# A change to a kernel

A Trainium2 kernel in raw Bass. Each change is traced through the code before it is run; then its result is given, and at the end why.

## The inputs

From the reference program:

~~~python
D_MODEL = 1024
BATCH = 1
SEQ = 1024
DEPTH = 2
DEC_BATCH = 1
DEC_SEQ = 64
PAST_LEN = 128
CHUNK = 64
D_CONV = D_MODEL
CONV_W = 3
RET_HEADS = 4
RET_DK = D_MODEL // 8
RET_DV = D_MODEL // 4
D_QK = RET_HEADS * RET_DK
D_RV = RET_HEADS * RET_DV
IN_SIZES = (D_CONV, D_CONV, D_CONV, D_CONV, D_QK, D_QK, D_RV, D_RV, D_MODEL, D_MODEL)
D_IN = sum(IN_SIZES)
ROPE_BASE = 10000.0
EPS = 1e-6
kernel_name = "gated_shortconv_retention_stream_step"
_drawn_inputs = setup_inputs
def setup_inputs(seed: int = 0) -> dict:
    key = jax.random.key(seed)
    ks = jax.random.split(key, 12)
    f32 = jnp.float32
    x_prompt = jax.random.normal(ks[0], (BATCH, SEQ, D_MODEL), f32)
    x_sample = jax.random.normal(ks[1], (DEC_BATCH, DEC_SEQ, D_MODEL), f32)
    state_conv = jax.random.normal(ks[2], (DEPTH, DEC_BATCH, CONV_W - 1, D_CONV), f32)
    state_ret = 0.5 * jax.random.normal(ks[3], (DEPTH, DEC_BATCH, RET_HEADS, RET_DK, RET_DV), f32)
    norm_g = 1.0 + 0.02 * jax.random.normal(ks[4], (DEPTH, D_MODEL), f32)
    w_in = jax.random.normal(ks[5], (DEPTH, D_MODEL, D_IN), f32) * D_MODEL ** -0.5
    conv_w = jax.random.normal(ks[6], (DEPTH, CONV_W, D_CONV), f32) * CONV_W ** -0.5
    w_a = jax.random.normal(ks[7], (DEPTH, D_CONV, D_MODEL), f32) * D_CONV ** -0.5
    w_r = jax.random.normal(ks[8], (DEPTH, D_RV, D_MODEL), f32) * D_RV ** -0.5
    w_o = jax.random.normal(ks[9], (DEPTH, D_MODEL, D_MODEL), f32) * D_MODEL ** -0.5
    final_g = 1.0 + 0.02 * jax.random.normal(ks[10], (D_MODEL,), f32)
    return {"x_prompt": x_prompt, "x_sample": x_sample, "state_conv": state_conv,
            "state_ret": state_ret, "norm_g": norm_g, "w_in": w_in, "conv_w": conv_w,
            "w_a": w_a, "w_r": w_r, "w_o": w_o, "final_g": final_g}
def setup_inputs(seed=0):
    import zlib
    import numpy as np
    out = dict(_drawn_inputs(seed))
    spreads = {}
    factors = {}
    for name, (base, spread) in spreads.items():
        noise = np.random.default_rng([zlib.crc32(name.encode()), seed]).standard_normal(out[name].shape)
        drawn = base * np.exp(spread * noise) if base else spread * noise
        out[name] = __import__('jax').numpy.asarray(drawn.astype(out[name].dtype))
    for name, factor in factors.items():
        out[name] = (out[name] * factor).astype(out[name].dtype)
    return out
~~~

## The kernel

This version passes the check below. Parts that the changes do not touch are left out, as marked.

~~~python
import concourse.bass as bass
from concourse import mybir
from contextlib import ExitStack
F32 = mybir.dt.float32
F32R = mybir.dt.float32r
ALU = mybir.AluOpType
ACT = mybir.ActivationFunctionType
ds = bass.ds
P = 128
D = 1024
KT = D // P
SEQ, DEC, PAST = 1024, 64, 128
LAYERS = 2
HEADS, DK, DV = 4, 128, 256
CHUNK = 128
NCH = SEQ // CHUNK
GAP = SEQ
SAMP = SEQ + 2
TAIL = SAMP + DEC
COLS = TAIL + 2
BANK = 512
THIRD = COLS // 3
EPS = 1e-6
OPEN = 1
HC, B_, C_, ZA, Q_, K_, V_, ZR, GA, GR = 0, 1024, 2048, 3072, 4096, 4608, 5120, 6144, 7168, 8192
WL = 96
UL = 120
BL = 52
W_GR, W_A, W_AG, W_O = 32, 40, 72, 88
U_GR, U_A, U_AG, U_O = 56, 64, 96, 112
MASK, KDEC, KDECS, OA_, OB_, G128, G64 = 0, 128, 129, 130, 131, 132, 133
NHC = 134
PG, PW, PF, PS = 0, 16, 64, 72
NPAR = 104
def build(nc, x_prompt, x_sample, state_conv, state_ret, norm_g, w_in, conv_w, w_a, w_r, w_o, final_g,
          rope_c, head_c, ident_c, y_prompt, y_sample, conv_p, ret_p, conv_s, ret_s, x_keep):
    with ExitStack() as ctx:
# ... lines 38 to 40 left out
        def place(name, shape, dtype, offset=None):
            n = 4
            for s in shape[1:]:
                n *= s
            if dtype == mybir.dt.bfloat16:
                n //= 2
            if offset is None:
                offset = at[0]
                at[0] += (n + 31) // 32 * 32
            return nc.alloc_sbuf_tensor_at(name, shape, dtype, offset=base + offset), (offset + n + 31) // 32 * 32
        TILE = COLS * 4
        act_hi, _ = place("act_hi", [P, KT, COLS], F32R)
        act_lo, _ = place("act_lo", [P, KT, COLS], F32R)
        y_rows, _ = place("y_rows", [P, 2, D], F32, offset=0)
        r_at = at[0]
        r, _ = place("r", [P, KT, COLS], F32)
        x_rows, _ = place("x_rows", [P, NCH, D], F32, offset=r_at)
        yT, _ = place("yT", [P, KT, COLS], F32, offset=r_at)
        area = at[0]
        at[0] += 2 * KT * TILE
        x, _ = place("x", [P, KT, COLS], F32, offset=area)
        prod_hi, e = place("prod_hi", [P, KT, COLS], F32R, offset=area)
        prod_lo, _ = place("prod_lo", [P, KT, COLS], F32R, offset=e)
        o_hi, e = place("o_hi", [P, 2, COLS], F32R, offset=area)
        o_lo, e = place("o_lo", [P, 2, COLS], F32R, offset=e)
        qT, e = place("qT", [P, COLS], F32, offset=e)
        kT, _ = place("kT", [P, COLS], F32, offset=e)
        S, e = place("S", [P, NCH + 2, DV], F32, offset=e)
        V, e = place("V", [P, NCH + 1, DV], F32, offset=e)
        K, e = place("K", [P, NCH + 1, DK], F32, offset=e)
        Pr, e = place("Pr", [P, NCH + 1, CHUNK], F32, offset=e)
        zs, e = place("zs", [P, 2, COLS], F32, offset=e)
# ... lines 73 to 80 left out
        w_hi = [place(f"w_hi{s}", [P, D], F32R)[0] for s in range(2)]
        w_lo = [place(f"w_lo{s}", [P, D], F32R)[0] for s in range(2)]
        T0, _ = place("T0", [P, COLS], F32)
        t1_at = at[0]
        U, _ = place("U", [P, COLS + 4], F32)
        par_rows, _ = place("par_rows", [P, P], F32, offset=t1_at + 64)
        T1 = U[:, 2:2 + COLS]
        ident, _ = place("ident", [P, P + 2], F32)
        ones, _ = place("ones", [P, P], F32)
        par, _ = place("par", [P, NPAR], F32)
        hc, _ = place("hc", [P, NHC], F32)
        conv_keep, _ = place("conv_keep", [P, 2, 2, KT], F32)
        sums, _ = place("sums", [P, 9], F32)
        means, _ = place("means", [P, 9], F32)
        power, _ = place("power", [P, 9], F32)
        rstds, _ = place("rstds", [P, 9], F32)
        neg_half, _ = place("neg_half", [P, 9], F32)
        zero, _ = place("zero", [P, 1], F32)
        assert at[0] <= nc.sbuf_usable_end - base, (at[0], nc.sbuf_usable_end - base)
        I = ident[:, 2:2 + P]
        ps = ctx.enter_context(nc.psum_tensor("ps", [P, 8, BANK], F32))
        psf = ps[:, :, :].rearrange("p b n -> p (b n)")
        def slot(s):
            return ps[:, 3 * s:3 * s + 3, 0:THIRD]
        def cols(a):
            return a.rearrange("p (c n) -> p c n", c=3)
        small = psf[:, 6 * BANK:8 * BANK]
        small_k = small.rearrange("p (c n) -> p c n", n=CHUNK)
        small_v = small.rearrange("p (c n) -> p c n", n=DV)
        k_s = ps[0:DEC, 6, 0:DK]
        v_s = ps[0:DEC, 6, DK:DK + DV]
        score_s = ps[0:DEC, 7, 0:DEC]
        o_s = ps[:, 6, 0:2 * DEC].rearrange("p (v n) -> p v n", v=2)
        T1s = T1[:, 0:2 * DEC].rearrange("p (v n) -> p v n", v=2)
        def sem(name):
            return ctx.enter_context(nc.semaphore(name))
# ... lines 117 to 127 left out
        weights_split = sem("weights_split")
        weights_started = sem("weights_started")
        unit_done = sem("unit_done")
        slot_read = [sem(f"slot_read{s}") for s in range(2)]
        small_done = sem("small_done")
        small_read = sem("small_read")
        ssq_cleared = sem("ssq_cleared")
        squared = sem("squared")
        ssq_added = sem("ssq_added")
        norm_summed = sem("norm_summed")
        mean_ready = sem("mean_ready")
        norm_power = sem("norm_power")
        diag_ready = sem("diag_ready")
        rstd_spread = sem("rstd_spread")
        normed = sem("normed")
        h_hi_ready = sem("h_hi_ready")
        h_ready = sem("h_ready")
        x_stored = sem("x_stored")
        x_loaded = [sem(f"x_loaded{g}") for g in range(4)]
        rope_loaded = sem("rope_loaded")
        head_loaded = sem("head_loaded")
        state_loaded = sem("state_loaded")
# ... lines 150 to 152 left out
        roped = sem("roped")
        z_gate = sem("z_gate")
# ... lines 155 to 161 left out
        o_hi_ready = sem("o_hi_ready")
        o_split = sem("o_split")
        r_cleared = sem("r_cleared")
        r_gated = sem("r_gated")
# ... lines 166 to 181 left out
        block = ctx.enter_context(nc.Block())
        def chunk_cols(c):
            return (c * CHUNK, CHUNK) if c < NCH else (SAMP, DEC)
# ... lines 185 to 192 stand in the diff
            for c in range(NCH):
                sp.dma_start(x_rows[:, c, :], x_prompt[0, c * P:(c + 1) * P, :]).then_inc(rows_loaded[c], 16)
            sp.dma_start(T0[0:DEC, 0:D], x_sample[0]).then_inc(rows_loaded[NCH], 16)
            def load(n, s, src, shape_k, first=False):
                if not first:
                    sp.wait_ge(weights_split, n - 1)
                sp.dma_start(w_raw[s][:, :].rearrange("p (k n) -> p k n", k=shape_k), src).then_inc(weights_loaded[s], 16)
            def w_in_at(l, col):
                return w_in[l, :, ds(col, P)].rearrange("(k p) n -> p k n", p=P)
            def w_r_at(l, h, half):
                return w_r[l, ds(h * DV, DV), half * 512:half * 512 + 512].rearrange("(k p) n -> p k n", p=P)
# ... lines 204 to 218 stand in the diff
                    for g in range(4):
                        sp.dma_start(x_keep[:, 2 * g:2 * g + 2, :], x[:, 2 * g:2 * g + 2, :]).then_inc(x_stored, 16)
                sp.wait_ge(x_stored, 64 * (l + 1))
                sp.wait_ge(h_ready, KT * (l + 1))
                sp.dma_start(rope[:, :, :], rope_c.rearrange("a p n -> p a n")).then_inc(rope_loaded, 16)
# ... lines 224 to 232 stand in the diff
                    for j, part in enumerate((HC, C_, B_, ZA)):
                        load(l * WL + W_A + m * 4 + j, j % 2, w_in_at(l, part + m * P), KT)
# ... lines 235 to 244 left out
                with nc.allow_non_contiguous_dma(reason="two rows of 1024 from feature-major columns"):
                    for row in range(2):
                        sp.dma_start(conv_p[l, 0, row].rearrange("(k p) -> p k", p=P), conv_keep[:, 0, row, :]).then_inc(conv_stored, 16)
                        sp.dma_start(conv_s[l, 0, row].rearrange("(k p) -> p k", p=P), conv_keep[:, 1, row, :]).then_inc(conv_stored, 16)
                with sp.Fori(1, KT // 2) as i:
# ... lines 250 to 255 stand in the diff
                        sp.dma_start(x_keep[:, 2 * g:2 * g + 2, :], x[:, 2 * g:2 * g + 2, :]).then_inc(x_stored, 16)
            for c in range(NCH + 1):
# ... lines 258 to 267 left out
        def _(pool):
# ... lines 269 to 285 left out
            def o_pow(i, rows, c0, n):
                pool.wait_ge(o_mean, i + 1)
                nc.gpsimd.tensor_tensor(power[0:rows, c0:c0 + n], means[0:rows, c0:c0 + n],
                                        neg_half[0:rows, c0:c0 + n], ALU.pow).then_inc(o_power, 1)
            def head(l, h):
                wb, _, _ = head_bases(l, h)
                w2 = l * (WL // 2) + (0 if isinstance(h, int) else h * 4 - 1)
                first = isinstance(h, int)
# ... lines 294 to 305 stand in the diff
                split(l * WL, l * (WL // 2), 0)
                split(l * WL + 1, l * (WL // 2), 1, l * UL)
# ... lines 308 to 317 left out
        def _(act):
# ... lines 319 to 334 left out
            act.wait_ge(x_cols_act, 5)
            act.wait_ge(x_cols_dve, 4)
# ... lines 337 to 348 stand in the diff
                    act.wait_ge(small_done, b + 1)
                act.wait_ge(small_read, bb + OPEN)
# ... lines 351 to 353 left out
                def swap(j, scale):
                    unit(j)
# ... lines 356 to 387 stand in the diff
                    batch(b0 + B_OA + g)
# ... lines 389 to 402 stand in the diff
                    nc.scalar.activation(act_hi[:, m, :], (T0[:, :], T1)[m % 2], ACT.Copy).then_inc(h_hi_ready, 1)
                act.wait_ge(x_stored, l * 64 + 64)
                act.wait_ge(h_ready, l * KT + KT)
# ... lines 406 to 414 stand in the diff
                        nc.scalar.activation(cols((T0[:, :], T1)[j]), slot(j), ACT.Sigmoid).then_inc(slot_read[j], 1)
                act.wait_ge(r_gated, l * KT + KT + OPEN)
                act.wait_ge(states_stored, (l + 1) * (32 * HEADS) + OPEN)
                with act.Fori(0, KT) as m:
                    t = l * KT + m
                    u2 = l * (UL // 2) + U_A // 2 + m * 2
# ... lines 421 to 438 left out
                for m in range(KT):
                    act.wait_ge(merged, l * KT + m + 1 + OPEN)
                    nc.scalar.activation(act_hi[:, m, :], r[:, m, :], ACT.Copy).then_inc(m_hi_ready, 1)
                with act.Fori(0, KT // 2) as i:
                    for j in range(2):
                        act.wait_ge(slot_read[j], l * (UL // 2) + U_O // 2 + i + 1 + OPEN)
                        square(l * KT + KT, i * 2 + j)
            for c in range(0, NCH + 1, 1):
                act.wait_ge(y_turned, c + 1)
                if c >= 2:
                    act.wait_ge(y_stored[c % 2], 16 * (c // 2))
                rows = P if c < NCH else DEC
                nc.scalar.activation(y_rows[0:rows, c % 2, :], psf[0:rows, 3 * BANK * (c % 2):3 * BANK * (c % 2) + D], ACT.Copy).then_inc(y_read, 1)
        @block.vector
        def _(dve):
            V_ = nc.vector
# ... lines 455 to 472 left out
            def norm_scale(k):
                dve.wait_ge(norm_summed, k + 1)
                V_.tensor_scalar(means[:, 0:NCH], ps[:, 3, 0:NCH], 1.0 / D, EPS, ALU.mult, ALU.add)
                V_.tensor_scalar(means[0:DEC, 8:9], ps[0:DEC, 3, 8:9], 1.0 / D, EPS, ALU.mult, ALU.add).then_inc(mean_ready, 1)
                dve.wait_ge(norm_power, k + 1)
                V_.tensor_tensor(T0[:, 0:SEQ].rearrange("p (c n) -> p c n", n=P), I[:, None, :].to_broadcast([P, NCH, P]),
# ... lines 479 to 489 stand in the diff
                    dve.wait_ge(small_done, b + 1)
                def rotate(j, out, scale):
                    unit(j)
                    dve.wait_ge(swapped, n * 2 + j + 1)
                    V_.tensor_tensor(T0[:, :], T0[:, :], rope[:, 1, :], ALU.mult).then_inc(swapped_sin, 1)
# ... lines 495 to 508 stand in the diff
                        i = V_.tensor_copy(S[:, 0, :], small_v[:, 0, :])
                    else:
                        i = V_.scalar_tensor_tensor(S[:, c, :], S[:, c - 1, :], hc[:, G128:G128 + 1], small_v[:, c % 4, :], ALU.mult, ALU.add)
                    i.then_inc(small_read if last else scanned, 1)
                def normalise(k, rows, c0, nch, src):
                    dve.wait_ge(o_squared, n * 3 + k + 1)
                    V_.tensor_scalar(means[0:rows, c0:c0 + nch], sums[0:rows, c0:c0 + nch], hc[0:rows, OA_:OA_ + 1], EPS, ALU.mult, ALU.add).then_inc(o_mean, 1)
                    dve.wait_ge(o_power, n * 3 + k + 1)
                    V_.tensor_scalar(rstds[0:rows, c0:c0 + nch], power[0:rows, c0:c0 + nch], hc[0:rows, OB_:OB_ + 1], None, ALU.mult).then_inc(o_rstd, 1)
# ... lines 518 to 577 stand in the diff
                def normal_tile(m):
                    V_.scalar_tensor_tensor((T0[:, :], T1)[m % 2], x[:, m, :], par[:, ds(l * KT + m + PG, 1)], rstd_cols, ALU.mult, ALU.mult).then_inc(normed, 1)
                normal_tile(0)
                for m in range(KT):
                    if m + 1 < KT:
                        if m:
                            dve.wait_ge(h_ready, l * KT + m)
# ... lines 585 to 589 left out
                for half in (o_hi, o_lo):
                    V_.memset(half[:, :, GAP:SAMP].bitcast(F32), 0.0)
                    V_.memset(half[:, :, TAIL:COLS].bitcast(F32), 0.0).then_inc(r_cleared, 1)
# ... lines 593 to 609 stand in the diff
                        V_.tensor_tensor(rm, rm, (T0[:, :], T1)[j], ALU.mult).then_inc(r_gated, 1)
                with dve.Fori(0, KT) as m:
                    t = l * KT + m
                    u2 = l * (UL // 2) + U_A // 2 + m * 2
# ... lines 614 to 655 left out
                for g in range(4):
                    dve.wait_ge(x_loaded[g], l * 16 + 16)
                    for j in range(2):
                        m = 2 * g + j
                        dve.wait_ge(unit_done, l * UL + U_O + m + 1 + OPEN)
                        V_.tensor_tensor(cols(x[:, m, :]), slot(j), cols(x[:, m, :]), ALU.add).then_inc(slot_read[j], 1)
                        add_squares(l + 1, m)
            norm_scale(LAYERS)
            dve.wait_ge(rstd_spread, LAYERS + 1)
            for m in range(KT):
                V_.scalar_tensor_tensor(yT[:, m, :], x[:, m, :], par[:, PF + m:PF + m + 1], rstd_cols, ALU.mult, ALU.mult).then_inc(normed, 1)
        @block.tensor
        def _(pe):
            mm = nc.tensor.matmul
            pe.sem_inc(weights_started, OPEN)
            pe.sem_inc(unit_done, OPEN)
            pe.wait_ge(consts_loaded, 80)
            nc.tensor.transpose(ps[:, 6, 0:NPAR], par_rows[0:NPAR, :], I[0:NPAR, 0:NPAR]).then_inc(params_turned, 1)
            for c in range(NCH + 1):
# ... lines 675 to 677 left out
                _, n = chunk_cols(c)
                src = x_rows[:, c, :] if c < NCH else T0[0:DEC, 0:D]
# ... lines 680 to 683 left out
            def norm_sums(k):
# ... lines 685 to 689 left out
                i.then_inc(norm_summed, 1)
                pe.wait_ge(diag_ready, k + 1)
# ... lines 692 to 807 stand in the diff
                    for j in range(4):
                        unit(l * WL + W_A + m * 4 + j, l * (UL // 2) + U_A // 2 + m * 2 + j // 2, j % 2)
# ... lines 810 to 813 left out
                for j in range(2):
                    unit(l * WL + W_O + j, l * (UL // 2) + U_O // 2, j,
                         ready=(lambda k: pe.wait_ge(m_split, l * KT + k + 1)) if j == 0 else None)
# ... lines 817 to 833 left out
    half = DK // 2
# ... lines 835 to 857 left out
def kernel(**inputs):
# ... lines 859 to 864 left out
    for name in _INS:
        a = _np.ascontiguousarray(inputs[name])
        arrays[f"in_{name}_dram"] = a
        args.append(nc.dram_tensor(f"in_{name}_dram", a.shape, _mybir.dt.from_np(a.dtype), kind="ExternalInput").ap())
    for name, a in shape_constants(_np).items():
        arrays[name] = a
        args.append(nc.dram_tensor(name, a.shape, _mybir.dt.from_np(a.dtype), kind="ExternalInput").ap())
# ... lines 872 to 877 left out
~~~

## The check

Each version is built for the chip and then run in the instruction-level simulator with its race detector on. The run must end, and the outputs must be finite and agree with the reference within bounds. A version can fail by a data race, a semaphore race, a deadlock, NaN or inf, wrong values, a read of memory that it has not written, or a refusal by the build. The simulator fills memory that was never written with NaN and refuses most reads of bytes that still belong to an earlier tile.

## Change 1, to the kernel above

~~~diff
--- before.py
+++ after.py
@@ -185,8 +185,8 @@
         def head_bases(l, h):
             if isinstance(h, int) and h == 0:
                 return l * WL, l * (UL // 2), l * BL
-            return l * WL + h * 8 - 2, l * (UL // 2) + h * 7 - 4, l * BL + h * 13 - 2
-        B_KT, B_SC, B_V0, B_V1, B_X, B_KVA, B_KVB, B_S, B_OA, B_OB, B_OS = range(11)
+            return l * WL + h * 8 - 2, l * (UL // 2) + h * 7 - 4, l * BL + h * 13 - 3
+        B_KT, B_SC, B_V0, B_V1, B_X, B_KVA, B_KVB, B_S, B_OA, B_OB = range(10)
         @block.sync
         def _(sp):
             sp.sem_inc(conv_stored, OPEN)
@@ -204,15 +204,16 @@
             def loads_head(l, h, j0=0):
                 wb, _, _ = head_bases(l, h)
                 order = [K_ + h * DK, Q_ + h * DK, V_ + h * DV, V_ + h * DV + P, ZR + h * DV, ZR + h * DV + P]
+                first = isinstance(h, int)
+                if not first:
+                    order[2:2] = [None, None]
                 for j, col in enumerate(order):
-                    if j >= j0:
-                        load(wb + j, j % 2, w_in_at(l, col), KT)
-                if not (isinstance(h, int) and h == 0):
-                    for half in range(2):
-                        load(wb + 6 + half, half, w_r_at(l, h - 1, half), 2)
+                    if j < j0:
+                        continue
+                    load(wb + j, j % 2, w_r_at(l, h - 1, j - 2) if col is None else w_in_at(l, col), 2 if col is None else KT)
+            for j, col in enumerate((K_, Q_)):
+                load(j, j, w_in_at(0, col), KT, first=True)
             for l in range(LAYERS):
-                for j, col in enumerate((K_, Q_)):
-                    load(l * WL + j, j, w_in_at(l, col), KT, first=l == 0)
                 if l == 0:
                     sp.wait_ge(x_cols_act, 5)
                     sp.wait_ge(x_cols_dve, 4)
@@ -224,9 +225,11 @@
                 loads_head(l, 0, j0=2)
                 with sp.Fori(1, HEADS) as h:
                     loads_head(l, h)
+                for j in range(2):
+                    load(l * WL + W_GR - 2 + j, j, w_in_at(l, GR + j * P), KT)
                 for half in range(2):
-                    load(l * WL + W_GR - 2 + half, half, w_r_at(l, HEADS - 1, half), 2)
-                with sp.Fori(0, KT // 2) as i:
+                    load(l * WL + W_GR + half, half, w_r_at(l, HEADS - 1, half), 2)
+                with sp.Fori(1, KT // 2) as i:
                     for j in range(2):
                         load(l * WL + W_GR + i * 2 + j, j, w_in_at(l, GR + i * (2 * P) + j * P), KT)
                 with sp.Fori(0, KT) as m:
@@ -250,6 +253,8 @@
                     for j in range(2):
                         load(l * WL + W_O + i * 2 + j, j, w_o[l, :, ds(i * (2 * P) + j * P, P)].rearrange("(k p) n -> p k n", p=P), KT)
                 if l < LAYERS - 1:
+                    for j, col in enumerate((K_, Q_)):
+                        load((l + 1) * WL + j, j, w_in_at(l + 1, col), KT)
                     for g in range(4):
                         sp.wait_ge(slot_read[0], l * (UL // 2) + U_O // 2 + g + 1 + OPEN)
                         sp.wait_ge(slot_read[1], l * (UL // 2) + U_O // 2 + g + 1 + OPEN)
@@ -294,12 +299,9 @@
                 n3 = (l * HEADS + h) * 3
                 for j in range(2 if first else 1, 6 if first else 8):
                     split(wb + j, w2 + j // 2, j % 2)
-                if not first:
-                    o_pow(n3, DEC, 8, 1)
                 last = 6 if first else 8
                 split(wb + last, w2 + last // 2, 0)
-                if first:
-                    o_pow(n3, DEC, 8, 1)
+                o_pow(n3, DEC, 8, 1)
                 o_pow(n3 + 1, P, 0, 4)
                 o_pow(n3 + 2, P, 4, 4)
             with pool.Fori(0, LAYERS) as l:
@@ -337,12 +339,18 @@
             act.wait_ge(gaps_set, 2)
             with act.Fori(0, KT) as m:
                 square(0, m)
+            def output_high(b):
+                act.wait_ge(small_read, b + 1 + OPEN)
+                nc.scalar.activation(o_hi[:, :, SAMP:TAIL], T1s, ACT.Copy).then_inc(o_hi_ready, 1)
+                for v in range(2):
+                    act.wait_ge(small_read, b + v + 2 + OPEN)
+                    nc.scalar.activation(o_hi[:, v, 0:SEQ], T1[:, 0:SEQ], ACT.Copy).then_inc(o_hi_ready, 1)
             def head(l, h):
                 _, u2, bb = head_bases(l, h)
                 first = isinstance(h, int)
                 n = l * HEADS + h
-                w2 = u2
-                b0 = bb if first else bb + 2
+                b0 = bb if first else bb + 3
+                uv = 2 if first else 10
                 def unit(j):
                     act.wait_ge(unit_done, u2 * 2 + j + 1 + OPEN)
                 def batch(b):
@@ -356,32 +364,27 @@
                     act.wait_ge(roped, n * 2 + j + OPEN)
                     nc.scalar.activation(T0[0:64, :].rearrange("p (c n) -> p c n", c=3), slot(j)[64:128], ACT.Copy, scale=scale)
                     nc.scalar.activation(T0[64:128, :].rearrange("p (c n) -> p c n", c=3), slot(j)[0:64], ACT.Copy, scale=scale).then_inc(swapped, 1)
-                def o_high(hn, v, b):
-                    act.wait_ge(small_read, b + 1 + OPEN)
-                    nc.scalar.activation(o_hi[:, v, 0:SEQ], T1[:, 0:SEQ], ACT.Copy).then_inc(o_hi_ready, 1)
+                if not first:
+                    output_high(bb)
                 swap(0, DK ** -0.5)
-                if not first:
-                    o_high(n - 1, 0, bb)
                 swap(1, 1.0)
-                if not first:
-                    o_high(n - 1, 1, bb + 1)
-                unit(2)
-                act.wait_ge(roped, n * 2 + 2 + OPEN)
-                nc.scalar.activation(cols(T0[:, :]), slot(0), ACT.Copy).then_inc(slot_read[0], 1)
                 batch(b0 + B_KT)
                 act.wait_ge(head_loaded, n * 16 + 16)
                 nc.scalar.activation(K[:, 0:NCH, :], small_k, ACT.Identity, scale=hc[:, KDEC:KDEC + 1]).then_inc(small_read, 1)
-                unit(3)
-                act.wait_ge(o_split, n * 3 + OPEN)
-                nc.scalar.activation(cols(T1), slot(1), ACT.Copy).then_inc(slot_read[1], 1)
-                for v in range(2):
-                    unit(4 + v)
-                    nc.scalar.activation(cols(zs[:, v, :]), slot(v), ACT.Sigmoid).then_inc(z_gate, 1)
+                for v, t in enumerate((T0[:, :], T1)):
+                    unit(uv + v)
+                    if v == 0:
+                        act.wait_ge(roped, n * 2 + 2 + OPEN)
+                    else:
+                        act.wait_ge(o_split, n * 3 + OPEN)
+                    nc.scalar.activation(cols(t), slot(v), ACT.Copy).then_inc(slot_read[v], 1)
                     batch(b0 + B_V0 + v)
                     nc.scalar.activation(V[:, 0:NCH, v * P:(v + 1) * P], small_k, ACT.Copy).then_inc(small_read, 1)
                 batch(b0 + B_X)
                 nc.scalar.activation(K[0:DEC, NCH, :], k_s, ACT.Identity, scale=hc[0:DEC, KDECS:KDECS + 1])
                 nc.scalar.activation(V[0:DEC, NCH, :], v_s, ACT.Copy).then_inc(sample_copied, 1)
+                unit(uv + 2)
+                nc.scalar.activation(cols(zs[:, 0, :]), slot(0), ACT.Sigmoid).then_inc(z_gate, 1)
                 batch(b0 + B_S)
                 nc.scalar.activation(junk[0][0:DEC, :], small_v[0:DEC, 2, :], ACT.Square, accum_out=sums[0:DEC, 8:9]).then_inc(o_squared, 1)
                 for g in range(2):
@@ -389,14 +392,12 @@
                     for c in range(4):
                         i = nc.scalar.activation(junk[c][:, :], small_v[:, c, :], ACT.Square, accum_out=sums[:, 4 * g + c:4 * g + c + 1])
                     i.then_inc(o_squared, 1)
-                act.wait_ge(small_read, b0 + B_OS + 1 + OPEN)
-                nc.scalar.activation(o_hi[:, :, SAMP:TAIL], T1s, ACT.Copy).then_inc(o_hi_ready, 1)
+                    if g == 0:
+                        unit(uv + 3)
+                        nc.scalar.activation(cols(zs[:, 1, :]), slot(1), ACT.Sigmoid).then_inc(z_gate, 1)
                 act.wait_ge(sample_state, n + 1)
                 act.dma_start(ret_p[ds(l, 1), 0, ds(h, 1)].rearrange("a b p n -> (a b p) n"), S[:, NCH - 1, :]).then_inc(states_stored, 16)
                 act.dma_start(ret_s[ds(l, 1), 0, ds(h, 1)].rearrange("a b p n -> (a b p) n"), S[:, NCH, :]).then_inc(states_stored, 16)
-            def o_high_last(l, v):
-                act.wait_ge(small_read, l * BL + BL - 2 + v + 1 + OPEN)
-                nc.scalar.activation(o_hi[:, v, 0:SEQ], T1[:, 0:SEQ], ACT.Copy).then_inc(o_hi_ready, 1)
             with act.Fori(0, LAYERS) as l:
                 for m in range(KT):
                     act.wait_ge(normed, l * KT + m + 1)
@@ -406,9 +407,12 @@
                 head(l, 0)
                 with act.Fori(1, HEADS) as h:
                     head(l, h)
-                for v in range(2):
-                    o_high_last(l, v)
-                with act.Fori(0, KT // 2) as i:
+                output_high(l * BL + BL - 3)
+                for j in range(2):
+                    act.wait_ge(unit_done, l * UL + U_GR - 8 + j + 1 + OPEN)
+                    act.wait_ge(o_split, (l * HEADS + HEADS) * 3 + OPEN)
+                    nc.scalar.activation(cols((T0[:, :], T1)[j]), slot(j), ACT.Sigmoid).then_inc(slot_read[j], 1)
+                with act.Fori(1, KT // 2) as i:
                     for j in range(2):
                         act.wait_ge(unit_done, l * UL + U_GR + i * 2 + j + 1 + OPEN)
                         act.wait_ge(r_gated, l * KT + i * 2 + j + OPEN)
@@ -479,11 +483,23 @@
                                  power[:, 0:NCH, None].to_broadcast([P, NCH, P]), ALU.mult)
                 V_.tensor_scalar(T0[0:DEC, GAP:COLS], ident[0:DEC, 0:DEC + 4], power[0:DEC, 8:9], None, ALU.mult).then_inc(diag_ready, 1)
             rstd_cols = psf[:, 3 * BANK:3 * BANK + COLS]
+            def gated_output(hn, b):
+                dve.wait_ge(small_done, b + 1)
+                V_.tensor_tensor(T1s, o_s, zs[:, :, SAMP:TAIL], ALU.mult).then_inc(small_read, 1)
+                dve.wait_ge(o_hi_ready, hn * 3 + 1)
+                V_.tensor_tensor(o_lo[:, :, SAMP:TAIL], T1s, o_hi[:, :, SAMP:TAIL].bitcast(F32), ALU.subtract).then_inc(o_split, 1)
+                for v in range(2):
+                    dve.wait_ge(small_done, b + v + 2)
+                    dve.wait_ge(o_split, hn * 3 + v + 1 + OPEN)
+                    V_.tensor_tensor(T1[:, 0:SEQ], small, zs[:, v, 0:SEQ], ALU.mult).then_inc(small_read, 1)
+                    dve.wait_ge(o_hi_ready, hn * 3 + v + 2)
+                    V_.tensor_tensor(o_lo[:, v, 0:SEQ], T1[:, 0:SEQ], o_hi[:, v, 0:SEQ].bitcast(F32), ALU.subtract).then_inc(o_split, 1)
             def head(l, h):
                 _, u2, bb = head_bases(l, h)
                 first = isinstance(h, int)
                 n = l * HEADS + h
-                b0 = bb if first else bb + 2
+                b0 = bb if first else bb + 3
+                uv = 2 if first else 10
                 def unit(j):
                     dve.wait_ge(unit_done, u2 * 2 + j + 1 + OPEN)
                 def batch(b):
@@ -495,14 +511,8 @@
                     V_.scalar_tensor_tensor(cols(out[:, :]), slot(j), scale, cols(rope[:, 0, :]), ALU.mult, ALU.mult).then_inc(slot_read[j], 1)
                     dve.wait_ge(slot_read[j], u2 + 1 + OPEN)
                     V_.tensor_tensor(out[:, :], out[:, :], T0[:, :], ALU.add).then_inc(roped, 1)
-                def gated_output(hn, v, b):
-                    batch(b)
-                    dve.wait_ge(o_split, hn * 3 + v + 1 + OPEN)
-                    V_.tensor_tensor(T1[:, 0:SEQ], small, zs[:, v, 0:SEQ], ALU.mult).then_inc(small_read, 1)
-                    dve.wait_ge(o_hi_ready, hn * 3 + v + 2)
-                    V_.tensor_tensor(o_lo[:, v, 0:SEQ], T1[:, 0:SEQ], o_hi[:, v, 0:SEQ].bitcast(F32), ALU.subtract).then_inc(o_split, 1)
                 def add_r(w):
-                    unit(6 + w)
+                    unit(2 + w)
                     V_.tensor_tensor(cols(r[:, w, :]), slot(w % 2), cols(r[:, w, :]), ALU.add).then_inc(slot_read[w % 2], 1)
                 def scan(c, last):
                     if c == 0:
@@ -518,60 +528,45 @@
                     dve.wait_ge(o_rstd, n * 3 + k + 1)
                     V_.tensor_tensor(V[0:rows, c0:c0 + nch, :], src, rstds[0:rows, c0:c0 + nch, None].to_broadcast([rows, nch, DV]), ALU.mult).then_inc(small_read, 1)
                 dve.wait_ge(rope_loaded, l * 16 + 16)
+                if not first:
+                    dve.wait_ge(slot_read[1], u2 + OPEN)
+                    gated_output(n - 1, bb)
                 rotate(0, kT, DK ** -0.5)
-                if not first:
-                    gated_output(n - 1, 0, bb)
                 rotate(1, qT, 1.0)
                 if not first:
-                    gated_output(n - 1, 1, bb + 1)
+                    for w in range(KT):
+                        add_r(w)
                 batch(b0 + B_SC)
                 dve.wait_ge(head_loaded, n * 16 + 16)
                 V_.tensor_tensor(Pr[:, 0:NCH, :], small_k, hc[:, None, MASK:MASK + CHUNK].to_broadcast([P, NCH, CHUNK]), ALU.mult).then_inc(small_read, 1)
-                for v in range(2):
-                    unit(4 + v)
-                    dve.wait_ge(z_gate, n * 2 + v + 1)
-                    V_.tensor_tensor(cols(zs[:, v, :]), slot(v), cols(zs[:, v, :]), ALU.mult).then_inc(slot_read[v], 1)
-                if not first:
-                    add_r(0)
                 batch(b0 + B_X)
                 dve.wait_ge(sample_copied, n + 1)
                 V_.tensor_tensor(Pr[0:DEC, NCH, 0:DEC], score_s, hc[0:DEC, MASK:MASK + DEC], ALU.mult).then_inc(small_read, 1)
-                if not first:
-                    add_r(1)
+                def silu(v):
+                    unit(uv + 2 + v)
+                    dve.wait_ge(z_gate, n * 2 + v + 1)
+                    V_.tensor_tensor(cols(zs[:, v, :]), slot(v), cols(zs[:, v, :]), ALU.mult).then_inc(slot_read[v], 1)
                 batch(b0 + B_KVA)
                 for c in range(4):
                     if c:
                         dve.wait_ge(scanned, n * 6 + c)
                     scan(c, c == 3)
-                if not first:
-                    add_r(2)
+                silu(0)
                 batch(b0 + B_KVB)
                 dve.wait_ge(small_read, b0 + B_KVA + 1 + OPEN)
                 for c in range(4, 8):
                     if c > 4:
                         dve.wait_ge(scanned, n * 6 + c - 1)
                     scan(c, c == 7)
-                if not first:
-                    add_r(3)
                 batch(b0 + B_S)
                 dve.wait_ge(state_loaded, n * 16 + 16)
                 V_.scalar_tensor_tensor(S[:, NCH, :], S[:, NCH + 1, :], hc[:, G64:G64 + 1], small_v[:, 0, :], ALU.mult, ALU.add).then_inc(sample_state, 1)
                 normalise(0, DEC, 8, 1, small_v[0:DEC, 2:3, :])
-                if not first:
-                    add_r(4)
                 batch(b0 + B_OA)
                 normalise(1, P, 0, 4, small_v)
-                if not first:
-                    add_r(5)
-                    add_r(6)
+                silu(1)
                 batch(b0 + B_OB)
                 normalise(2, P, 4, 4, small_v)
-                if not first:
-                    add_r(7)
-                batch(b0 + B_OS)
-                V_.tensor_tensor(T1s, o_s, zs[:, :, SAMP:TAIL], ALU.mult).then_inc(small_read, 1)
-                dve.wait_ge(o_hi_ready, n * 3 + 1)
-                V_.tensor_tensor(o_lo[:, :, SAMP:TAIL], T1s, o_hi[:, :, SAMP:TAIL].bitcast(F32), ALU.subtract).then_inc(o_split, 1)
             with dve.Fori(0, LAYERS) as l:
                 norm_scale(l)
                 dve.wait_ge(rstd_spread, l + 1)
@@ -593,17 +588,15 @@
                 head(l, 0)
                 with dve.Fori(1, HEADS) as h:
                     head(l, h)
-                for v in range(2):
-                    b = l * BL + BL - 2 + v
-                    dve.wait_ge(small_done, b + 1)
-                    dve.wait_ge(o_split, (l * HEADS + HEADS - 1) * 3 + v + 1 + OPEN)
-                    V_.tensor_tensor(T1[:, 0:SEQ], small, zs[:, v, 0:SEQ], ALU.mult).then_inc(small_read, 1)
-                    dve.wait_ge(o_hi_ready, (l * HEADS + HEADS - 1) * 3 + v + 2)
-                    V_.tensor_tensor(o_lo[:, v, 0:SEQ], T1[:, 0:SEQ], o_hi[:, v, 0:SEQ].bitcast(F32), ALU.subtract).then_inc(o_split, 1)
+                dve.wait_ge(slot_read[1], l * (UL // 2) + (U_GR - 8) // 2 + OPEN)
+                gated_output(l * HEADS + HEADS - 1, l * BL + BL - 3)
                 for w in range(KT):
-                    dve.wait_ge(unit_done, l * UL + U_GR - 8 + w + 1 + OPEN)
+                    dve.wait_ge(unit_done, l * UL + U_GR - 6 + w + 1 + OPEN)
                     V_.tensor_tensor(cols(r[:, w, :]), slot(w % 2), cols(r[:, w, :]), ALU.add).then_inc(slot_read[w % 2], 1)
-                with dve.Fori(0, KT // 2) as i:
+                for j in range(2):
+                    dve.wait_ge(slot_read[j], l * (UL // 2) + (U_GR - 8) // 2 + 5 + OPEN)
+                    V_.tensor_tensor(r[:, j, :], r[:, j, :], (T0[:, :], T1)[j], ALU.mult).then_inc(r_gated, 1)
+                with dve.Fori(1, KT // 2) as i:
                     for j in range(2):
                         dve.wait_ge(slot_read[j], l * (UL // 2) + U_GR // 2 + i + 1 + OPEN)
                         rm = r[:, ds(i * 2 + j, 1), :].rearrange("p a n -> p (a n)")
@@ -692,116 +685,135 @@
                 for c in range(NCH):
                     mm(psf[:, 3 * BANK + c * P:3 * BANK + (c + 1) * P], ones[:, :], T0[:, c * P:(c + 1) * P], start=True, stop=True)
                 mm(psf[:, 5 * BANK:5 * BANK + DEC + 4], ones[0:DEC, :], T0[0:DEC, GAP:COLS], start=True, stop=True).then_inc(rstd_spread, 1)
-            def product(s, ws, wk, hi, lo, ktiles, wt_off, wt_step, ready=None, starts=True):
-                i = None
-                for k in range(ktiles):
+            def tile_products(s, ws, hi, lo, k, ktiles, a):
+                terms = ((w_hi[ws], hi), (w_hi[ws], lo), (w_lo[ws], hi))
+                done = []
+                for t, (w, b) in enumerate(terms):
+                    for c in range(3):
+                        done.append(mm(ps[:, 3 * s + c, 0:THIRD], w[:, a:a + P], b[:, k, c * THIRD:(c + 1) * THIRD],
+                                       start=(k == 0 and t == 0), stop=(k == ktiles - 1 and t == 2)))
+                return done
+            def unit(n, u2, s, hi=act_hi, lo=act_lo, between={}, ready=None):
+                pe.wait_ge(weights_split, n + 1)
+                pe.wait_ge(slot_read[s], u2 + OPEN)
+                for k in range(KT):
+                    if k in between:
+                        between[k]()
                     if ready is not None:
                         ready(k)
-                    a = wt_off + k * wt_step
-                    terms = ((w_hi[ws], hi), (w_hi[ws], lo), (w_lo[ws], hi))
-                    for x_, (w, b) in enumerate(terms):
-                        for c in range(3):
-                            i = mm(ps[:, 3 * s + c, 0:THIRD], w[:, a:a + P], b[:, k, c * THIRD:(c + 1) * THIRD],
-                                   start=(k == 0 and x_ == 0), stop=(k == ktiles - 1 and x_ == 2))
-                            if starts and k == 0 and x_ == 0 and c == 0:
-                                i.then_inc(weights_started, 1)
-                return i
-            def unit(n, u2, s, hi=act_hi, lo=act_lo, ready=None, waits=()):
-                pe.wait_ge(weights_split, n + 1)
-                pe.wait_ge(slot_read[s], u2 + OPEN)
-                product(s, s, 0, hi, lo, KT, 0, P, ready).then_inc(unit_done, 1)
-            def out_turn(v, b):
-                pe.wait_ge(small_read, b + OPEN)
-                for c in range(NCH):
-                    i = nc.tensor.transpose(small_k[:, c, :], V[:, c, v * P:(v + 1) * P], I)
-                i.then_inc(small_done, 1)
-            def w_r_unit(l, n0, u2, w, o_ready):
+                    done = tile_products(s, s, hi, lo, k, KT, k * P)
+                    if k == 0:
+                        done[0].then_inc(weights_started, 1)
+                done[-1].then_inc(unit_done, 1)
+            def first_units(l):
+                for s in range(2):
+                    pe.wait_ge(weights_split, l * WL + s + 1)
+                    pe.wait_ge(slot_read[s], l * (UL // 2) + OPEN)
+                for k in range(KT):
+                    pe.wait_ge(h_ready, l * KT + k + 1)
+                    for s in range(2):
+                        done = tile_products(s, s, act_hi, act_lo, k, KT, k * P)
+                        if k == (0, KT - 1)[s]:
+                            done[0].then_inc(weights_started, 1)
+                        if k == KT - 1:
+                            done[-1].then_inc(unit_done, 1)
+            def w_r_unit(n0, u2, w, o_ready):
                 if w % 4 == 0:
                     pe.wait_ge(weights_split, n0 + w // 4 + 1)
                 if w == 0:
                     pe.wait_ge(o_split, o_ready + OPEN)
                 pe.wait_ge(slot_read[w % 2], u2 + w // 2 + OPEN)
-                product(w % 2, w // 4, 0, o_hi, o_lo, 2, (w % 4) * P, 512, None, starts=w % 4 == 0).then_inc(unit_done, 1)
+                for k in range(2):
+                    done = tile_products(w % 2, w // 4, o_hi, o_lo, k, 2, (w % 4) * P + k * 512)
+                    if k == 0 and w % 4 == 0:
+                        done[0].then_inc(weights_started, 1)
+                done[-1].then_inc(unit_done, 1)
+            def turn_output_sample(b):
+                pe.wait_ge(small_read, b + OPEN)
+                for v in range(2):
+                    i = mm(o_s[:, v, :], V[0:DEC, NCH, v * P:(v + 1) * P], I[0:DEC, 0:DEC], start=True, stop=True)
+                i.then_inc(small_done, 1)
+            def turn_output(v, b):
+                pe.wait_ge(small_read, b + OPEN)
+                for c in range(NCH):
+                    i = nc.tensor.transpose(small_k[:, c, :], V[:, c, v * P:(v + 1) * P], I)
+                i.then_inc(small_done, 1)
+            def output_batches(bb):
+                return {2: lambda: turn_output_sample(bb), 5: lambda: turn_output(0, bb + 1),
+                        7: lambda: turn_output(1, bb + 2)}
             def head(l, h):
                 n0, u2, bb = head_bases(l, h)
                 first = isinstance(h, int)
                 n = l * HEADS + h
-                b0 = bb if first else bb + 2
-                def filler(w):
-                    if not first:
-                        w_r_unit(l, n0 + 6, u2 + 3, w, n * 3)
-                if first:
-                    unit(n0, u2, 0, ready=lambda k: pe.wait_ge(h_ready, l * KT + k + 1))
-                else:
-                    unit(n0, u2, 0)
-                if not first:
-                    out_turn(0, bb)
-                unit(n0 + 1, u2, 1)
-                if not first:
-                    out_turn(1, bb + 1)
-                unit(n0 + 2, u2 + 1, 0)
-                pe.wait_ge(small_read, b0 + B_KT + OPEN)
-                pe.wait_ge(roped, n * 2 + 1 + OPEN)
-                for c in range(NCH):
-                    i = nc.tensor.transpose(small_k[:, c, :], kT[:, c * CHUNK:(c + 1) * CHUNK], I)
-                i.then_inc(small_done, 1)
-                unit(n0 + 3, u2 + 1, 1)
-                pe.wait_ge(small_read, b0 + B_SC + OPEN)
-                pe.wait_ge(roped, n * 2 + 2 + OPEN)
-                for c in range(NCH):
-                    i = mm(small_k[:, c, :], kT[:, c * CHUNK:(c + 1) * CHUNK], qT[:, c * CHUNK:(c + 1) * CHUNK], start=True, stop=True)
-                i.then_inc(small_done, 1)
-                for v, src in enumerate((T0[:, :], T1)):
-                    unit(n0 + 4 + v, u2 + 2, v)
+                b0 = bb if first else bb + 3
+                n1, u1 = (n0 + 2, u2 + 1) if first else (n0 + 4, u2 + 5)
+                def turn_keys():
+                    pe.wait_ge(small_read, b0 + B_KT + OPEN)
+                    pe.wait_ge(roped, n * 2 + 1 + OPEN)
+                    for c in range(NCH):
+                        i = nc.tensor.transpose(small_k[:, c, :], kT[:, c * CHUNK:(c + 1) * CHUNK], I)
+                    i.then_inc(small_done, 1)
+                def scores():
+                    pe.wait_ge(small_read, b0 + B_SC + OPEN)
+                    pe.wait_ge(roped, n * 2 + 2 + OPEN)
+                    for c in range(NCH):
+                        a = c * CHUNK
+                        i = mm(small_k[:, c, :], kT[:, a:a + CHUNK], qT[:, a:a + CHUNK], start=True, stop=True)
+                    i.then_inc(small_done, 1)
+                def turn_values(v):
                     pe.wait_ge(small_read, b0 + B_V0 + v + OPEN)
-                    pe.wait_ge(slot_read[v], u2 + 2 + OPEN)
+                    pe.wait_ge(slot_read[v], u1 + 1 + OPEN)
                     for c in range(NCH):
-                        i = nc.tensor.transpose(small_k[:, c, :], src[:, c * CHUNK:(c + 1) * CHUNK], I)
+                        i = nc.tensor.transpose(small_k[:, c, :], (T0[:, :], T1)[v][:, c * CHUNK:(c + 1) * CHUNK], I)
                     i.then_inc(small_done, 1)
-                filler(0)
-                pe.wait_ge(small_read, b0 + B_X + OPEN)
-                mm(score_s, kT[:, SAMP:TAIL], qT[:, SAMP:TAIL], start=True, stop=True)
-                nc.tensor.transpose(k_s, kT[:, SAMP:TAIL], I)
-                for v, src in enumerate((T0[:, :], T1)):
-                    i = nc.tensor.transpose(v_s[:, v * P:(v + 1) * P], src[:, SAMP:TAIL], I)
-                i.then_inc(small_done, 1)
-                filler(1)
-                for g in range(2):
+                def sample_batch():
+                    pe.wait_ge(small_read, b0 + B_X + OPEN)
+                    mm(score_s, kT[:, SAMP:TAIL], qT[:, SAMP:TAIL], start=True, stop=True)
+                    nc.tensor.transpose(k_s, kT[:, SAMP:TAIL], I)
+                    for v, src in enumerate((T0[:, :], T1)):
+                        i = nc.tensor.transpose(v_s[:, v * P:(v + 1) * P], src[:, SAMP:TAIL], I)
+                    i.then_inc(small_done, 1)
+                def keys_by_values(g):
                     pe.wait_ge(small_read, b0 + B_KVA + g + OPEN)
                     for c in range(4):
                         i = mm(small_v[:, c, :], K[:, 4 * g + c, :], V[:, 4 * g + c, :], start=True, stop=True)
                     i.then_inc(small_done, 1)
-                    filler(2 + g)
-                pe.wait_ge(small_read, b0 + B_S + OPEN)
-                pe.wait_ge(state_loaded, n * 16 + 16)
-                mm(small_v[:, 0, :], K[0:DEC, NCH, :], V[0:DEC, NCH, :], start=True, stop=True)
-                mm(small_v[0:DEC, 2, :], Pr[0:DEC, NCH, 0:DEC], V[0:DEC, NCH, :], start=True, stop=False)
-                mm(small_v[0:DEC, 2, :], qT[:, SAMP:TAIL], S[:, NCH + 1, :], start=False, stop=True).then_inc(small_done, 1)
-                filler(4)
-                for g in range(2):
+                def sample_output():
+                    pe.wait_ge(small_read, b0 + B_S + OPEN)
+                    pe.wait_ge(state_loaded, n * 16 + 16)
+                    mm(small_v[:, 0, :], K[0:DEC, NCH, :], V[0:DEC, NCH, :], start=True, stop=True)
+                    mm(small_v[0:DEC, 2, :], Pr[0:DEC, NCH, 0:DEC], V[0:DEC, NCH, :], start=True, stop=False)
+                    mm(small_v[0:DEC, 2, :], qT[:, SAMP:TAIL], S[:, NCH + 1, :], start=False, stop=True).then_inc(small_done, 1)
+                def outputs(g):
                     pe.wait_ge(small_read, b0 + B_OA + g + OPEN)
                     for c in range(4 * g, 4 * g + 4):
                         i = mm(small_v[:, c % 4, :], Pr[:, c, :], V[:, c, :], start=True, stop=c == 0)
                         if c:
                             i = mm(small_v[:, c % 4, :], qT[:, c * CHUNK:(c + 1) * CHUNK], S[:, c - 1, :], start=False, stop=True)
                     i.then_inc(small_done, 1)
-                    filler(5 + 2 * g)
-                    if g == 0:
-                        filler(6)
-                pe.wait_ge(small_read, b0 + B_OS + OPEN)
-                for v in range(2):
-                    i = mm(o_s[:, v, :], V[0:DEC, NCH, v * P:(v + 1) * P], I[0:DEC, 0:DEC], start=True, stop=True)
-                i.then_inc(small_done, 1)
+                if first:
+                    first_units(l)
+                else:
+                    unit(n0, u2, 0, between=output_batches(bb))
+                    unit(n0 + 1, u2, 1)
+                    for w in range(KT):
+                        w_r_unit(n0 + 2, u2 + 1, w, n * 3)
+                unit(n1, u1, 0, between={5: turn_keys, 7: scores} if first else {2: turn_keys, 6: scores})
+                unit(n1 + 1, u1, 1, between={3: lambda: turn_values(0)})
+                unit(n1 + 2, u1 + 1, 0, between={2: lambda: turn_values(1), 4: sample_batch, 6: lambda: keys_by_values(0)})
+                unit(n1 + 3, u1 + 1, 1, between={1: lambda: keys_by_values(1), 3: sample_output, 5: lambda: outputs(0)})
+                outputs(1)
             with pe.Fori(0, LAYERS) as l:
                 norm_sums(l)
                 head(l, 0)
                 with pe.Fori(1, HEADS) as h:
                     head(l, h)
-                out_turn(0, l * BL + BL - 2)
-                out_turn(1, l * BL + BL - 1)
+                for j in range(2):
+                    unit(l * WL + W_GR - 2 + j, l * (UL // 2) + (U_GR - 8) // 2, j,
+                         between=output_batches(l * BL + BL - 3) if j == 0 else {})
                 for w in range(KT):
-                    w_r_unit(l, l * WL + W_GR - 2, l * (UL // 2) + (U_GR - 8) // 2, w, (l * HEADS + HEADS) * 3)
-                with pe.Fori(0, KT // 2) as i:
+                    w_r_unit(l * WL + W_GR, l * (UL // 2) + (U_GR - 6) // 2, w, (l * HEADS + HEADS) * 3)
+                with pe.Fori(1, KT // 2) as i:
                     for j in range(2):
                         unit(l * WL + W_GR + i * 2 + j, l * (UL // 2) + U_GR // 2 + i, j)
                 with pe.Fori(0, KT) as m:
~~~

### Trace

1. Hunks, in order.
 - `head_bases`: batch base becomes `h * 13 - 3`; `B_OS` goes.
 - SP: w_r loads move to places 2 and 3 of a head; GR tiles 0 and 1 load before the last w_r pair; the next layer's K and Q load earlier (`w_raw`, `weights_loaded`).
 - Pool: `o_pow(n3, ...)` now always follows the last split.
 - ACT: `output_high` (`o_hi`, `T1`, `small_read`), V copies before the sigmoids, GR tiles 0 and 1 peeled off.
 - DVE: `gated_output` moves to the next head's start; `add_r` and `silu` are reordered (`zs`, `r`, `slot_read`).
 - PE: small batches (banks 6, 7) go between k steps of units; `first_units` interleaves slots 0 and 1 (banks 0-5).

2. Batch numbers. Head 0 has ten, 0..9. Head 1: bb = 13 - 3 = 10, outputs 10, 11, 12, b0 = 13, up to 22. Head 3: bb = 36, b0 = 39, up to 48. The tail uses `BL - 3` = 49, 50, 51, for 52 = BL. PE emits KT, SC, V0, V1, X, KVA, KVB, S, OA, OB in index order, and each has one `small_read` increment. The numbers agree.

3. Unit and weight numbers. Head 0 has 6 units, 3 per slot; a later head has 2 + 8 + 4 = 14, 7 per slot. Head 1: u2 = 7 - 4 = 3. After head 3, 48 units, which is `U_GR - 8`. A later head's V units are 10 and 11, matching `uv = 10`; `add_r` uses 2 + w; `u1 = u2 + 5`. Weights: head 1 starts at 6, w_r at 8 and 9, V at 10 = `n0 + 4`. The tail has GR at 30 and 31, w_r at 32 and 33, GR from 34 to 39, then `W_A` = 40. SP's load order matches, with w_r half `j - 2` in raw slot `j % 2`.

4. Can Pool's later `o_pow` lock up? The last split of a head refills slot 0; its waits stand in left-out lines. If it needs the preceding unit to have started, PE gives `done[0].then_inc(weights_started, 1)` at k = 0 of `n1 + 3`, before `sample_output` at k = 3. The `o_pow` is then reached without needing outputs(0). No cycle appears in the printed lines.

5. The output handover. PE `unit(n0, u2, 0, between=output_batches(bb))` waits on `slot_read[0]` at u2 + OPEN, which `silu(0)` of the previous head supplies. Batch bb turns the sample; DVE writes T1s and increments `small_read`; ACT `output_high` waits `b + 1 + OPEN`, writes o_hi; DVE waits `hn * 3 + 1`. The v = 0 and v = 1 rounds follow likewise. DVE rewrites T1 only after `o_split` at `hn*3 + v + 1 + OPEN`. Does `gated_output` read zs before silu has landed? `dve.wait_ge(slot_read[1], u2 + OPEN)` closes zs half 1, and half 0 is closed through PE's slot 0 wait and `small_done`.

6. zs overwritten too early? ACT's sigmoid of the next head follows `act.wait_ge(o_split, n * 3 + OPEN)`, after all three gated reads. V is rewritten after `batch(b0 + B_V0 + v)`, later on PE than the three output batches. kT and qT are rotated after `gated_output`, hence after outputs(1) read qT.

7. Now `first_units(l)`. Its gates are `weights_split`, `slot_read[s]` at `l * (UL // 2) + OPEN` for both slots, then for each k `pe.wait_ge(h_ready, l * KT + k + 1)`, followed by `tile_products` for s = 0 and s = 1. For s = 1 the output is `ps[:, 3 + c, 0:THIRD]`: banks 3, 4, 5, columns 0..363.

8. What else lives in banks 3-5 then? `rstd_cols = psf[:, 3 * BANK:3 * BANK + COLS]`, that is 1092 columns from bank 3: all of 3 and 4 and the first 68 columns of 5. PE fills it in the norm and signals `rstd_spread`. DVE reads it in every `normal_tile(m)`, through `scalar_tensor_tensor(... x[:, m, :], par[...], rstd_cols ...)`, for m = 0..7. The diff neither moves it nor copies it.

9. Trace for l = 0. DVE runs `normal_tile(0)`; trip m = 0 runs `normal_tile(1)` with no wait, then the left-out lines finish tile 0. At m = 1, DVE executes `dve.wait_ge(h_ready, 1)` and then `normal_tile(2)`, reading banks 3-5. PE's k = 0 waits `h_ready` ≥ 1, the same value. Its slot 0 products take nine matmuls, then slot 1's first matmul writes bank 3 with `start=True`. `normal_tile(2)` and this write share only that predecessor.

10. Middle and last trips: m = 6 has DVE wait `h_ready` ≥ 6 and read `rstd_cols` for tile 7, while PE at k = 5 needs only `h_ready` ≥ 6. PE may thus have written banks 3-5 six times before the last read.

11. Could another gate hold PE back? `slot_read[1]` counts unit reads. For l = 1 it needs 60 + OPEN, which layer 0's final `slot_read[j]` additions give before `norm_scale(1)` begins. It does not follow the rstd reads. `weights_split` concerns weights only; the place of Pool's splits is partly unseen, but nothing printed ties them to `normed` 8. The removed code ran `unit(n0, u2, 0, ready=...)` alone in banks 0-2 through all eight `h_ready` waits, and only then slot 1; that ordering was the guard and it is gone.

12. Consequence. The Trainium skill's PSUM page states that a TensorE write and a VectorE read of one bank and quadrant at once raise a collision, and that the chip does not arbitrate. Beyond the bank conflict, the bytes overlap: columns 0..363 of bank 3 are rstd values for tokens 0..363, so tiles from m = 2 on may be scaled by partial sums. The values would be wrong too, but the unordered access is met first.

13. Remaining places. In the GR peel, ACT waits `o_split` before writing T1, PE's w_r units use slots after `+ 1` reads (24 + 1 = 25, `(U_GR - 6) // 2` = 25), and DVE waits `slot_read[j]` at 24 + 5 = 29 after its own adds. ACT's read plus four adds make five, so it agrees. The early K and Q loads wait `weights_split` at n - 1.

14. Weighing: counts, batches and handovers hold; the interleaved first pair writes banks 3-5 while DVE still needs `rstd_cols` there, in both layers, with no wait between. The forecast is a data race between the slot 1 matmul at k = 0 and `normal_tile(2)`.

Verdict before the run: it fails with a data race (chance of passing: 4 in 100).

### Result

The version failed with a data race.

~~~text
PsumBankConflict: PSUM bank conflict (core 0): DVE READ(ps) and the earlier PE WRITE(ps) both use PSUM bank 3, partitions 0-31, and nothing orders them: the earlier instruction is PE instruction #101 and engine DVE is only synchronized with PE instructions through #91.
Prior Instruction I-2447 :  PE Matmult out=[dt.float32@ps_set+1536:[[4096, 128], [1, 364]]] in=[dt.float32r@act_hi_49_set:[[8736, 128], [1, 364]], dt.float32r@w_hi1_75_set:[[1024, 128], [1, 128]]] start_tensor_calc=True stop_tensor_calc=False tile_size=(128, 128) tile_position=(0, 0) 
Current Instruction I-1516 : DVE TensorScalarPtr out=[dt.float32@T0_78_set:[[1092, 128], [1, 1092]]] in=[dt.float32@x_55_set+2184:[[8736, 128], [1, 1092]], dt.float32@par_83_set:R[DVE_tmp_1521][[104, 128], [1, 1]], dt.float32@ps_set+1536:[[4096, 128], [1, 1092]]] op0=AluOpType.mult reverse0=False op1=AluOpType.mult reverse1=False apply_transpose=False is_tensor_scalar_addr=False is_scalar_tensor_tensor=True is_tensor_tensor_scan=False negate_second_output=False  update:S[normed]++1
~~~

## Trying a fix

Step 9 found this: PE #101 (I-2447) is slot 1's `start=True` matmul at `ps+1536`, bank 3, and I-1516, writing `T0`, is `normal_tile` reading `rstd_cols` there. Slot 1 must follow the eighth `normed`; slot 0 can still follow each `h_ready`.

~~~diff
--- before.py
+++ after.py
@@ -712,9 +712,16 @@
                 for k in range(KT):
                     pe.wait_ge(h_ready, l * KT + k + 1)
-                    for s in range(2):
-                        done = tile_products(s, s, act_hi, act_lo, k, KT, k * P)
-                        if k == (0, KT - 1)[s]:
+                    tiles = [(0, k)]
+                    if k == KT - 2:
+                        tiles += [(1, j) for j in range(KT - 1)]
+                    elif k == KT - 1:
+                        tiles.append((1, k))
+                    for s, j in tiles:
+                        if s == 1 and j == 0:
+                            pe.wait_ge(normed, l * KT + KT)
+                        done = tile_products(s, s, act_hi, act_lo, j, KT, j * P)
+                        if j == (0, KT - 1)[s]:
                             done[0].then_inc(weights_started, 1)
-                        if k == KT - 1:
+                        if j == KT - 1:
                             done[-1].then_inc(unit_done, 1)
             def w_r_unit(n0, u2, w, o_ready):
~~~

The eighth `normed` of a layer comes from the last `rstd_cols` read, so slot 1 writes banks 3-5 only afterwards. That read needs `h_ready` 6 of the layer, none of PE's new products, so no cycle arises. `weights_started` and `unit_done` keep their order and counts. The remaining risk is a second fault among left-out waits, such as Pool's splits, which the early stop hid. Chance of passing: 77 in 100.

The patched version passed the check.

The run confirms the order: slot 1's first write waits for the layer's eighth `normed`, so the patch cures the fault in the simulator; it was not run on a chip. It gives up the step-by-step pairing, since slot 1's first seven k steps now run together after slot 0's seventh. The first six of them could start one step sooner, after slot 0's k = 5, behind the same `normed` wait (not run). The lines that raise `h_ready` are left out, so the claim that no cycle arises rested partly on them; the run reached its end.

## Why change 1 failed

The rule, from the message and the Trainium skill's PSUM page: two engines on one bank and quadrant must be ordered. Before the change all eight k steps of slot 0, with their `h_ready` waits, came before slot 1's first write.

A chip can go wrong too: where the two accesses overlap in time, that page gives PSUM_COLLISION and wrong read data. Columns 0 to 363 of banks 3 and 4 and the first 68 columns of bank 5 are also overwritten with partial sums, so tiles that read `rstd_cols` after that would be scaled wrongly (not run).

The trace in hindsight. The forecast was right, by the right cause. Steps 7 to 11 decided it; step 9 named the very pair, `normal_tile(2)` against slot 1's first matmul at k = 0.

One loose count: step 10 says PE may have "written banks 3-5 six times"; six k steps at three terms each are 18 matmuls per bank.

Step 4 rested on left-out Pool waits, and step 11 partly on the unseen place of the splits. The message settles the latter: it reports the pair as unordered. The patched version keeps the batches, unit numbers, GR peel and `o_pow` order and passed, so no fault in these showed in the simulator.

To carry over. When a change interleaves matmul groups that ran one after the other, list what still lives in the PSUM banks of the group that now starts earlier, and check that its first write waits for the last read of the old contents.
